# A change to a kernel

A Trainium2 kernel in Tile for eight cores. Each change is traced through the code before it is run; then its result is given, and at the end why.

## The inputs

From the reference program:

~~~python
D_MODEL = 1024
BATCH = 1
SEQ = 512
DEPTH = 2
MEM_LEN = 256
GRID_W = 64
CHUNK = 128
Q_BLOCK = 128
EPS = 1e-6
GM_GROUPS = 4
GM_GROUP_DIM = 128
GM_WIDTH = GM_GROUPS * GM_GROUP_DIM
HEAD_DIM = 64
N_Q_HEADS = 8
N_KV_HEADS = 2
Q_PER_KV = N_Q_HEADS // N_KV_HEADS
ATT_WIDTH = N_Q_HEADS * HEAD_DIM
KV_WIDTH = N_KV_HEADS * HEAD_DIM
ROPE_THETA = 10000.0
MIX_WIDTH = GM_WIDTH + ATT_WIDTH
IN_WIDTH = 2 * GM_WIDTH + ATT_WIDTH + 2 * KV_WIDTH
SPLITS = (GM_WIDTH, 2 * GM_WIDTH, 2 * GM_WIDTH + ATT_WIDTH, 2 * GM_WIDTH + ATT_WIDTH + KV_WIDTH)
X_HEADS = 4
X_HEAD_DIM = D_MODEL // X_HEADS
N_EXPERTS = 16
EC_FACTOR = 2
EXPERT_FF = 1024
kernel_name = 'hybrid_gmlp_gqa_ec_encoder'
_drawn_inputs = setup_float32
def setup_float32(seed: int = 0) -> dict:
    key = jax.random.key(0)
    ks = jax.random.split(key, 24)
    def nrm(k, shape, scale):
        return jax.random.normal(k, shape, jnp.float32) * scale
    def gain(k, shape):
        return 1.0 + 0.05 * jax.random.normal(k, shape, jnp.float32)
    L, D = DEPTH, D_MODEL
    return {
        'x': nrm(ks[0], (BATCH, SEQ, D), 1.0),
        'mem': nrm(ks[1], (BATCH, MEM_LEN, D), 1.0),
        'mix_norm_g': gain(ks[2], (L, D)),
        'w_in': nrm(ks[3], (L, D, IN_WIDTH), D ** -0.5),
        'gm_v_norm_g': gain(ks[4], (L, GM_WIDTH)),
        'gm_w_s': nrm(ks[5], (L, GM_GROUPS, CHUNK, CHUNK), CHUNK ** -0.5),
        'gm_b_s': gain(ks[6], (L, GM_GROUPS, CHUNK)),
        'q_norm_g': gain(ks[7], (L, HEAD_DIM)),
        'k_norm_g': gain(ks[8], (L, HEAD_DIM)),
        'branch_norm_g': gain(ks[9], (L, 2, GM_WIDTH)),
        'w_out': nrm(ks[10], (L, MIX_WIDTH, D), MIX_WIDTH ** -0.5),
        'xattn_norm_g': gain(ks[11], (L, D)),
        'mem_norm_g': gain(ks[12], (D,)),
        'xattn_w_q': nrm(ks[13], (L, D, D), D ** -0.5),
        'xattn_w_kv': nrm(ks[14], (L, D, 2 * D), D ** -0.5),
        'xattn_w_o': nrm(ks[15], (L, D, D), D ** -0.5),
        'ffn_norm_g': gain(ks[16], (L, D)),
        'w_router': nrm(ks[17], (L, D, N_EXPERTS), D ** -0.5),
        'w_gate': nrm(ks[18], (L, N_EXPERTS, D, EXPERT_FF), D ** -0.5),
        'w_up': nrm(ks[19], (L, N_EXPERTS, D, EXPERT_FF), D ** -0.5),
        'w_down': nrm(ks[20], (L, N_EXPERTS, EXPERT_FF, D), EXPERT_FF ** -0.5),
        'final_norm_g': gain(ks[21], (D,)),
    }
def setup_float32(seed=0):
    import zlib
    import numpy as np
    out = dict(_drawn_inputs(seed))
    spreads = {}
    factors = {'xattn_norm_g': 5.971, 'mem_norm_g': 5.861, 'ffn_norm_g': 2.703}
    for name, (base, spread) in spreads.items():
        noise = np.random.default_rng([zlib.crc32(name.encode()), seed]).standard_normal(out[name].shape)
        drawn = base * np.exp(spread * noise) if base else spread * noise
        out[name] = jnp.asarray(drawn.astype(out[name].dtype))
    for name, factor in factors.items():
        out[name] = (out[name] * factor).astype(out[name].dtype)
    return out
def setup_inputs():
    return {k: jnp.asarray(v).astype(jnp.bfloat16) for k, v in setup_float32(0).items()}
~~~

## The kernel

This version passes the check below. Parts that the changes do not touch are left out, as marked.

~~~python
import math
import numpy as np
import concourse.bass as bass
import concourse.tile as tile
from concourse import mybir
D = mybir.dt
F32, F16, BF, F32R = D.float32, D.float16, D.bfloat16, D.float32r
A = mybir.ActivationFunctionType
O = mybir.AluOpType
AX = mybir.AxisListType
G = [list(range(8))]
EPS = 1e-6
P = 128
EXP_SET = "natural_log_exp_and_others"
def input_shard_spec():
    c = ("core_a", "core_b", "hbm")
    return {
        "x": (None, c, None),
        "gm_w_s": (None, None, "hbm", None),
        "gm_b_s": (None, None, "hbm"),
        "w_gate": (None, c, None, None),
        "w_up": (None, c, None, None),
        "w_down": (None, c, None, None),
    }
def _tables():
# ... lines 26 to 30 left out
    C = np.repeat(cs, 2, axis=1).T
    S = np.repeat(sn, 2, axis=1).T.copy()
    S[0::2] *= -1
    rope = np.concatenate([np.tile(C, (2, 1)), np.tile(S, (2, 1))], 1).astype(np.float32)
# ... lines 35 to 38 left out
    i2 = np.tile(np.eye(64, dtype=np.float32), (2, 1))
    u = np.tile(np.triu(np.ones((64, 64), np.float32), 1), (2, 1))
    it = np.tile(np.arange(64, dtype=np.float32), 2)[:, None]
    cst = np.concatenate([ident, perm, blk, i2, u, it], 1).astype(np.float32)
    return rope, cst
def kernel(tc, ins, outs):
# ... lines 45 to 47 left out
    cst_d = nc.inline_tensor(cst_np, name="cst_tab")
    V, S, T, Q = nc.vector, nc.scalar, nc.tensor, nc.sync
    st = {"set": None, "pre": None, "since": []}
    def nosync(frm, to):
        tc.add_manual_dep(frm.ins, to.ins.name, mybir.DependencyInfo(mybir.DependencyClass.NoSync, mybir.DependencyReason.DATA), reason="act table order")
    def use_set(name):
        if st["set"] == name:
            return
        p = S.preload_act_table_set(name)
        for i in st["since"]:
            nosync(p, i)
        if st["pre"] is not None:
            nosync(p, st["pre"])
        st.update(set=name, pre=p, since=[])
    def act(out, in_, func, **kw):
        need = {A.Ln: EXP_SET, A.Exp: EXP_SET, A.Gelu_apprx_tanh: "gelu_apprx_tanh_and_others", A.Silu: "silu_and_others"}.get(func)
        if need:
            use_set(need)
        i = S.activation(out, in_, func, **kw)
        if need:
            nosync(i, st["pre"])
            st["since"].append(i)
        return i
    def mm(out, lhsT, rhs, start, stop, skip=False, **kw):
        return T.matmul(out, lhsT, rhs, start=start, stop=stop, skip_group_check=skip, **kw)
    with (
        tc.sbuf_pool(name="cst", bufs=1) as cp,
        tc.sbuf_pool(name="wts", bufs=1) as wp,
        tc.sbuf_pool(name="exch", bufs=1) as xp,
        tc.sbuf_pool(name="work", bufs=1) as kp,
        tc.psum_pool(name="ps", bufs=8) as pp,
    ):
        pid = nc.partition_id()
        def ps(shape, dtype=F32):
            return pp.tile(shape, dtype, tag="ps", name="ps")
        def wk(shape, dtype, tag, bufs=1):
            return kp.tile(shape, dtype, tag=tag, name=tag, bufs=bufs)
        use_set(EXP_SET)
        x_in = wk([64, 1024], BF, "vt")
        Q.dma_start(out=x_in[:], in_=ins["x"][0, :, :])
        cst = cp.tile([P, 513], F32, name="cst")
        S.dma_start(out=cst[:], in_=cst_d[:, :])
        mem_in = wk([P, 2, 1024], BF, "pt0")
        Q.dma_start(out=mem_in[:], in_=ins["mem"][0].rearrange("(c p) f -> p c f", p=128))
        rope = cp.tile([P, 2, 64], F32, name="rope")
        rope_src = rope_d[:, :].rearrange("p (a t) -> p a t", a=2)
        gls = [cp.tile([64, 128], BF, name="gl0"), cp.tile([64, 128], BF, name="gl1")]
        rows, nrow = {}, [0, 0]
        def gload(name, i, n, eng, parts):
            rows[name] = (i, nrow[i])
            for lo, hi, c0, c1, src, v in parts:
                o = gls[i][nrow[i] + lo : nrow[i] + hi, c0:c1]
                eng.dma_start(out=o if v is None else o.rearrange(v[0], **v[1]), in_=src)
            nrow[i] += n
        def rowsof(ap):
            return ap.rearrange("l (c p) -> (l c) p", p=128)
        gload("mix", 0, 16, S, [(0, 16, 0, 128, rowsof(ins["mix_norm_g"][:, :]), None)])
        gload("mem", 0, 8, S, [(0, 8, 0, 128, ins["mem_norm_g"][:].rearrange("(c p) -> c p", p=128), None)])
        for nm, key in (("qn", "q_norm_g"), ("kn", "k_norm_g")):
            src = ins[key][:, :].unsqueeze(1).broadcast_to([2, 2, 64])
            gload(nm, 0, 2, S, [(0, 2, 0, 128, src, ("l (s p) -> l s p", {"s": 2}))])
        gp = nc.gpsimd
        gp.dma_start(out=rope[:], in_=rope_src[:, :, bass.ds(pid * 64, 64)])
        gload("gv", 0, 8, gp, [(0, 8, 0, 128, rowsof(ins["gm_v_norm_g"][:, :]), None)])
        bn = ins["branch_norm_g"]
        gload("bg", 0, 8, gp, [(4 * l, 4 * l + 4, 0, 128, bn[l, 0, :].rearrange("(c p) -> c p", p=128), None) for l in range(2)])
        gload("ba", 0, 8, gp, [(4 * l, 4 * l + 4, 0, 128, bn[l, 1, :].rearrange("(s c p) -> c s p", s=2, p=64), ("c (s p) -> c s p", {"s": 2})) for l in range(2)])
        gload("xat", 1, 16, gp, [(0, 16, 0, 128, rowsof(ins["xattn_norm_g"][:, :]), None)])
        gload("ffn", 1, 16, gp, [(0, 16, 0, 128, rowsof(ins["ffn_norm_g"][:, :]), None)])
        gload("fin", 1, 8, gp, [(0, 8, 0, 128, ins["final_norm_g"][:].rearrange("(c p) -> c p", p=128), None)])
        NB = 5
        W, todo = {}, []
        def grab(src, n=1024):
            t = wp.tile([P, 8, 1024], BF, tag="w", name="w", bufs=NB)
            for k in range(8):
                Q.dma_start(out=t[:, k, 0:n], in_=src[:, k, :])
            return t
        def kp_(v):
            return v.rearrange("(k p) n -> p k n", p=128)
        def load_out(l):
            t = wp.tile([P, 8, 1024], BF, tag="w", name="w", bufs=NB)
            src = ins["w_out"][l]
            for k in range(4):
                Q.dma_start(out=t[:, k, :], in_=kp_(src)[:, k, :])
            v = src[512:1024, :].rearrange("(s c p) n -> s p c n", s=2, p=64)
            for s in range(2):
                for c in range(2):
                    Q.dma_start(out=t[s * 64 : s * 64 + 64, 4 + 2 * c : 6 + 2 * c, :], in_=v[s][:, 2 * c : 2 * c + 2, :])
            return t
        def load_kv(l):
            t = wp.tile([P, 8, 256], BF, tag="wkv", name="wkv")
            v = ins["xattn_w_kv"][l].rearrange("(k p) (s n) -> p k s n", p=128, s=2)
            for s in range(2):
                Q.dma_start(out=t[:, :, s * 128 : s * 128 + 128], in_=v[:, :, s, bass.ds(pid * 128, 128)])
            return t
        for l in range(2):
            todo += [
                (("qkv", l), lambda l=l: grab(kp_(ins["w_in"][l])[:, :, 1024:1792], n=768)),
                (("uv", l), lambda l=l: grab(kp_(ins["w_in"][l])[:, :, 0:1024])),
                (("out", l), lambda l=l: load_out(l)),
                (("q", l), lambda l=l: grab(kp_(ins["xattn_w_q"][l]))),
                (("o", l), lambda l=l: grab(kp_(ins["xattn_w_o"][l]))),
            ]
            for nm, e in (("w_gate", 0), ("w_up", 0), ("w_gate", 1), ("w_up", 1), ("w_down", 0), ("w_down", 1)):
                todo.append(((nm, e, l), lambda nm=nm, e=e, l=l: grab(kp_(ins[nm][l, e]))))
        def more(n=1):
            for _ in range(n):
                if todo:
                    key, f = todo.pop(0)
                    W[key] = f()
        more(1)
        wkv0 = load_kv(0)
        more(1)
        ws = wk([64, 8, 128], BF, "vp")
        gp.dma_start(out=ws[:], in_=ins["gm_w_s"][:, :, :, :].rearrange("l g i j -> i (l g) j"))
        bs = cp.tile([P, 8, 64], BF, name="bs")
        gp.dma_start(out=bs[:], in_=ins["gm_b_s"][:, :, :].rearrange("l g i -> (l g i)").unsqueeze(0).broadcast_to([P, 512]))
        wr = cp.tile([P, 16, 16], BF, name="wr")
        gp.dma_start(out=wr[:], in_=ins["w_router"][:, :, :].rearrange("l (k p) e -> p (l k) e", p=128))
        more(3)
        id32, blk32 = cst[:, 0:128], cst[:, 256:384]
        i2, upper, iota = cst[:, 384:448], cst[:, 448:512], cst[:, 512:513]
        def const(dtype, src, m, a, name, n=P):
            t = cp.tile([P, n], dtype, name=name)
            V.tensor_scalar(t[:], src[:, 0:n], m, a, op0=O.mult, op1=O.add)
            return t
        idbf = const(BF, id32, 1.0, 0.0, "idbf")
        o1024 = const(F32R, id32, 0.0, 1.0 / 1024, "o1024")
        b64r = const(F32R, blk32, 1.0 / 64, 0.0, "b64r")
        eps = cp.tile([P, 1], F32, name="eps")
        V.memset(eps[:], EPS)
        xT = cp.tile([P, 8, 64], F32, name="xT")
        xps = ps([P, 8, 64], BF)
        for c in range(8):
            T.transpose(xps[:, c, :], x_in[:, c * 128 : c * 128 + 128], idbf[0:64, 0:64])
        V.tensor_copy(xT[:], xps[:])
        gT = [cp.tile([P, 64], F32, name=f"gT{i}") for i in range(2)]
        def gains(i):
            n = nrow[i]
            gps = ps([P, 64], BF)
            T.transpose(gps[:, 0:n], gls[i][0:n, :], idbf[0:n, 0:n])
            V.tensor_copy(gT[i][:, 0:n], gps[:, 0:n])
        gains(0)
        def gain(name, l, n):
            i, a = rows[name]
            return gT[i][:, a + l * n : a + l * n + n]
        def consts2():
            r = {}
            r["id16"] = const(F16, id32, 1.0, 0.0, "id16")
            r["one32"] = const(F32, id32, 0.0, 1.0, "one32", n=64)
            r["blkb"] = const(BF, blk32, 1.0, 0.0, "blkb")
            r["o512"] = const(F32R, id32, 0.0, 1.0 / 512, "o512")
            r["negb"] = const(BF, id32, 0.0, -1.0, "negb")
            r["one16"] = const(F16, id32, 0.0, 1.0, "one16")
            wps = ps([P, 8, 64], BF)
            for i in range(8):
                T.transpose(wps[:, i, :], ws[:, i, :], idbf[0:64, 0:64])
            r["wst"] = cp.tile([P, 8, 64], BF, name="wst")
            V.tensor_copy(r["wst"][:], wps[:])
            return r
        km = [[xp.tile([P, 8, 256], F16, name=f"km{l}{i}") for i in range(2 - l)] for l in range(2)]
        vm = [xp.tile([P, 8, 2, 128], F16, name=f"vm{l}") for l in range(2)]
        ac = [xp.tile([P, 8], F32, name=f"ac{l}") for l in range(2)]
        def exchange(stream, *parts):
            outs_ = [p[0] for p in parts]
            with tc.collective(replica_groups=G, shared_outs=outs_, sems=len(parts), stream=stream) as cc:
                incs = [cc.remote_dma_broadcast_einops(dst, src, remote_sem=s_, **kw) for s_, (dst, src, kw) in zip(cc.sems, parts)]
                for s_, inc, dst in zip(cc.sems, incs, outs_):
                    cc.wait_inc(s_, inc, acquire=[dst])
        def rstd_of(pst, n, tag):
            ln = wk([P, n], F32, tag + "ln")
            act(ln[:], pst, A.Ln, bias=eps[:])
            rs = wk([P, n], F32, tag)
            act(rs[:], ln[:], A.Exp, scale=-0.5)
            return rs
        def col_stats(src, nch, ones):
            sq = wk([P, nch, 64], F32R, "sq", bufs=2)
            S.activation(sq[:], src, A.Square)
            pst = ps([P, 64])
            for c in range(nch):
                mm(pst[:], ones[:], sq[:, c, :], c == 0, c == nch - 1)
            return pst
        def bc(ap, n):
            return ap.unsqueeze(1).broadcast_to([ap.shape[0], n, ap.shape[-1]])
        def gb(g, n=64):
            return g.unsqueeze(2).broadcast_to([g.shape[0], g.shape[1], n])
        def scaled(src, g, nch, ns, tag):
            if ns == 1:
                h = wk([P, nch, 64], F16, tag + "h")
                for a in range(0, nch, 4):
                    V.tensor_tensor(h[:, a : a + 4, :], src[:, a : a + 4, :], gb(g[:, a : a + 4]), op=O.mult)
                return [h]
            xg = wk([P, nch, 64], F32, "xg")
            hi = wk([P, nch, 64], F16, tag + "h")
            lo = wk([P, nch, 64], F16, tag + "l")
            for a in range(0, nch, 4):
                z = slice(a, a + 4)
                V.tensor_tensor(xg[:, z, :], src[:, z, :], gb(g[:, z]), op=O.mult)
                V.tensor_copy(hi[:, z, :], xg[:, z, :])
            for a in range(0, nch, 4):
                z = slice(a, a + 4)
                V.tensor_tensor(lo[:, z, :], xg[:, z, :], hi[:, z, :], op=O.subtract)
            return [hi, lo]
        def split2(src, shape, tag):
            hi, lo = wk(shape, F16, tag), wk(shape, F16, tag + "l")
            V.tensor_copy(hi[:], src)
            V.tensor_tensor(lo[:], src, hi[:], op=O.subtract)
            return [hi, lo]
        def proj(out, lhs, hs, nk=8):
            n = nk * len(hs)
            i = 0
            for h in hs:
                for k in range(nk):
                    mm(out, lhs(k), h[:, k, :], i == 0, i == n - 1)
                    i += 1
        def proj_bank(out, nm, lhs, hs, ks, off=0):
            n = len(hs) * nm * len(ks)
            i = 0
            for h in hs:
                for m in range(nm):
                    for k in ks:
                        mm(out[:, m, :], lhs(m, k), h[:, k - off, :], i == 0, i == n - 1, True)
                        i += 1
        def memory_norm():
            mh = xp.tile([P, 2, 8, 256], F16, tag="x3", name="mh")
            g = gain("mem", 0, 8)
            pst = ps([P, 256])
            for b in range(2):
                pt = ps([P, 4, 2, 128], BF)
                for f in range(4):
                    for c in range(2):
                        fc = b * 4 + f
                        T.transpose(pt[:, f, c, :], mem_in[:, c, fc * 128 : fc * 128 + 128], idbf[:])
                ptv = pt[:].rearrange("p f c n -> p f (c n)")
                sq = wk([P, 4, 256], F32R, "pt1")
                S.activation(sq[:], ptv, A.Square)
                for f in range(4):
                    fc = b * 4 + f
                    mm(pst[:], o1024[:], sq[:, f, :], fc == 0, fc == 7)
                    S.activation(mh[:, 0, fc, :], ptv[:, f, :], A.Copy, scale=g[:, fc : fc + 1])
                    V.scalar_tensor_tensor(mh[:, 1, fc, :], ptv[:, f, :], g[:, fc : fc + 1], mh[:, 0, fc, :], op0=O.mult, op1=O.subtract)
            mrs = rstd_of(pst[:], 256, "mrs")
            pT = ps([P, 2, 128])
            for c in range(2):
                T.transpose(pT[:, c, :], mrs[:, c * 128 : c * 128 + 128], id32)
            mcol = wk([P, 2], F32, "mcol")
            V.tensor_copy(mcol[:], pT[:, :, 0])
            return mh, mrs, mcol
        def memory_kv(l, wkv, mem):
            mh, mrs, mcol = mem
            nh = 2 if l == 0 else 1
            pk = ps([P, 256])
            n = 8 * nh
            for i in range(n):
                mm(pk[:], wkv[:, i % 8, 0:128], mh[:, i // 8, i % 8, :], i == 0, i == n - 1)
            pv = ps([P, 2, 128])
            for c in range(2):
                for i in range(n):
                    mm(pv[:, c, :], mh[:, i // 8, i % 8, c * 128 : c * 128 + 128], wkv[:, i % 8, 128:256], i == 0, i == n - 1)
            if l == 0:
                k32 = wk([P, 256], F32, "rz")
                V.tensor_tensor(k32[:], pk[:], mrs[:], op=O.mult)
                ks = split2(k32[:], [P, 256], "ks")
            else:
                ks = [wk([P, 256], F16, "ks")]
                V.tensor_tensor(ks[0][:], pk[:], mrs[:], op=O.mult)
            vs = wk([P, 2, 128], F16, "vs")
            for c in range(2):
                S.activation(vs[:, c, :], pv[:, c, :], A.Copy, scale=mcol[:, c : c + 1])
            exchange("mem", *[(km[l][i][:], ks[i][:], {"repeat": "R p f -> S p R f"}) for i in range(2 - l)], (vm[l][:], vs[:], {"repeat": "R p c f -> S p R c f"}))
        def layer(l, mid):
            ns = 2 if l == 0 else 1
            AT = F32 if l == 0 else F16
# ... lines 321 to 353 left out
            vva = xp.tile([P, 512], AT, tag="vva", name="vva")
            kva = [xp.tile([P, 512], F16, tag=f"kva{i}", name="kva") for i in range(ns)]
# ... lines 356 to 377 left out
            pgv = ps([P, 4, 64])
            proj_bank(pgv, 4, lambda m, k: wB[:, k, 512 + m * 128 : 640 + m * 128], hs, range(8))
            pgu = ps([P, 4, 64])
            proj_bank(pgu, 4, lambda m, k: wB[:, k, m * 128 : m * 128 + 128], hs, range(8))
            gv = wk([P, 4, 64], F32, "gv")
            V.tensor_tensor(gv[:], pgv[:], bc(rs[:], 4), op=O.mult)
            gu = wk([P, 4, 64], F32, "gu")
            V.tensor_tensor(gu[:], pgu[:], bc(rs[:], 4), op=O.mult)
            act(gv[:], gv[:], A.Gelu_apprx_tanh)
            act(gu[:], gu[:], A.Gelu_apprx_tanh)
            if l == 0:
                C.update(consts2())
                gains(1)
            pgs = col_stats(gv[:], 4, C["o512"])
            rv = rstd_of(pgs[:], 64, "rsv")
            vn = wk([P, 4, 64], AT, "vn")
            V.tensor_tensor(vn[:], gv[:], bc(rv[:], 4), op=O.mult)
            va = xp.tile([P, 8, 256], AT, tag="x1", name="va")
            exchange("va", (va[:], vn[:].rearrange("p g t -> p (g t)"), {"repeat": "R p f -> S p R f"}))
            more(2)
            mid(0)
            ka = kva
            idA = id32 if l == 0 else C["id16"][:]
            pvt = ps([P, 4, 128], AT)
            for j in range(4):
                T.transpose(pvt[:, j, :], vva[:, j * 128 : j * 128 + 128], idA)
            vt = wk([P, 4, 128], AT, "vt")
            V.tensor_copy(vt[:], pvt[:])
            mx = wk([P, 4], BF, "mx")
            dg = wk([P, 4, 128], BF, "dg")
            pt = [wk([P, 4, 256], AT, f"pt{kv}") for kv in range(2)]
            for i in range(2):
                for kv in range(2):
                    h0 = kv * 64
                    sp = ps([P, 512])
# ... lines 413 to 416 left out
            for jp in range(2):
                for kv in range(2):
                    h0 = kv * 64
                    sT = ps([P, 2, 256])
                    for jj in range(2):
                        j = jp * 2 + jj
                        for n, (ki, qi) in enumerate(((0, 0), (0, 1), (1, 0))[: 2 * ns - 1]):
                            mm(sT[:, jj, :], ka[ki][h0 : h0 + 64, j * 128 : j * 128 + 128], qf[qi][h0 : h0 + 64, :, :], jj == 0 and n == 0, False, True)
                    for jj in range(2):
                        for i in range(2):
                            mm(sT[:, jj, i * 128 : i * 128 + 128], C["negb"][:], dg[:, kv * 2 + i, :], False, jj == 1 and i == 1, True)
                    act(pt[kv][:, jp * 2 : jp * 2 + 2, :], sT[:], A.Exp, scale=0.125)
            vp = wk([P, 4, 2, 64], AT, "vp")
            V.tensor_copy(vp[:].rearrange("p g r t -> p r g t"), va[:, bass.ds((pid // 2) * 2, 2), :].rearrange("p r (g t) -> p r g t", g=4))
            pv2 = ps([P, 4, 128], AT)
            for g in range(4):
                T.transpose(pv2[:, g, :], vp[:, g, :, :], idA)
            vs = [wk([P, 4, 128], F16, f"vtk{i}") for i in range(ns)]
            V.tensor_copy(vs[0][:], pv2[:])
            if ns == 2:
                V.tensor_tensor(vs[1][:], pv2[:], vs[0][:], op=O.subtract)
            pmx = ps([P, 4, 64])
            for g in range(4):
                for i, v in enumerate(vs):
                    mm(pmx[:, g, :], v[:, g, :], C["wst"][:, l * 4 + g, :], i == 0, i == ns - 1)
            gm = wk([P, 4, 64], F32, "gm")
            V.tensor_tensor(gm[:], pmx[:], gb(gain("gv", l, 4)), op=O.mult)
            V.tensor_tensor(gm[:], gm[:], bs[:, l * 4 : l * 4 + 4, :], op=O.add)
            V.tensor_tensor(gm[:], gm[:], gu[:], op=O.mult)
            def branch(src, g, k0, tag):
                pb = col_stats(src[:], 4, C["o512"])
                hb = scaled(src, g, 4, ns, "mg" + tag)
                rb = rstd_of(pb[:], 64, "rb" + tag)
                pw = ps([P, 8, 64])
                proj_bank(pw, 8, lambda m, k: W["out", l][:, k, m * 128 : m * 128 + 128], hb, range(k0, k0 + 4), off=k0)
                u = wk([P, 8, 64], F32, "xg")
                V.tensor_tensor(u[:], pw[:], bc(rb[:], 8), op=O.mult)
                V.tensor_tensor(xT[:], xT[:], u[:], op=O.add)
            branch(gm, gain("bg", l, 4), 0, "g")
            po = ps([P, 256])
            pz = ps([P, 256])
            on = C["one32"][:] if l == 0 else C["one16"][:, 0:64]
            for dst, lw in ((pz, lambda j, h: on), (po, lambda j, h: vt[:, j, h : h + 64])):
                for j in range(4):
                    for kv in range(2):
                        h0 = kv * 64
                        mm(dst[h0 : h0 + 64, :], lw(j, h0), pt[kv][:, j, :], j == 0, j == 3)
            rz = wk([P, 256], F32, "rz")
            act(rz[:], pz[:], A.Ln)
            act(rz[:], rz[:], A.Exp, scale=-1.0)
            at = wk([P, 4, 64], F32, "at")
            V.tensor_tensor(at[:].rearrange("p c t -> p (c t)"), po[:], rz[:], op=O.mult)
            branch(at, gain("ba", l, 4), 4, "a")
            more()
            pst = col_stats(xT[:], 8, o1024)
            hs = scaled(xT, gain("xat", l, 8), 8, ns, "h")
            rs = rstd_of(pst[:], 64, "rsx")
            pq2 = ps([P, 8, 64])
            proj_bank(pq2, 8, lambda m, k: W["q", l][:, k, m * 128 : m * 128 + 128], hs, range(8))
            more()
            if ns == 1:
                q2 = [wk([P, 8, 64], F16, "q2")]
                V.tensor_tensor(q2[0][:], pq2[:], bc(rs[:], 8), op=O.mult)
            else:
                q32 = wk([P, 8, 64], F32, "xg")
# ... lines 482 to 527 left out
            def token_stats():
                sqd = wk([P, 8, 128], F32R, "pt1")
                S.activation(sqd[:, :, 0:64], xT[:], A.Square)
                gp.tensor_tensor(sqd[:, :, 64:128], xT[:], xT[:], op=O.mult)
                pcol = ps([P, 2])
                for k in range(8):
                    mm(pcol[:], sqd[:, k, :], o1024[:, 0:2], k == 0, k == 7)
                return rstd_of(pcol[:, 0:1], 1, "rst")
            def token_major(h, dtype, rcol, idt, tag):
                pht = ps([64, 1024], dtype)
                for c in range(8):
                    T.transpose(pht[:, c * 128 : c * 128 + 128], h[:, c, :], idt)
                ht = wk([64, 1024], dtype, tag)
                V.tensor_scalar(ht[:, 0:512], pht[:, 0:512], rcol[0:64, :], None, op0=O.mult)
                S.activation(ht[:, 512:1024], pht[:, 512:1024], A.Copy, scale=rcol[0:64, :])
                return ht
# ... lines 544 to 551 left out
            nmx = wk([P, 1], F32, "nmx")
            V.tensor_reduce(nmx[:], plg[:], axis=AX.X, op=O.max, negate=True)
            V.tensor_tensor(nmx[:], nmx[:], rcol[:], op=O.mult)
            ex = wk([P, 16], F32, "ex")
            sm = wk([P, 1], F32, "sm")
            act(ex[:], plg[:], A.Exp, scale=rcol[:], bias=nmx[:], accum_out=sm[:])
            V.reciprocal(sm[:], sm[:])
            af = wk([P, 8], F32, f"af{l}")
            ev = ex[:].rearrange("p (s e) -> p e s", e=2)
            for o in range(2):
                V.tensor_scalar(af[o * 64 : o * 64 + 64, :], ev[o * 64 : o * 64 + 64, o, :], sm[o * 64 : o * 64 + 64, :], None, op0=O.mult)
            exchange("ac", (ac[l][:], af[:], {"rearrange": "R p S -> S p R"}))
            ht = token_major(hs[0], F16, rcol, C["id16"][:], "vp")
            ha = xp.tile([P, 4, 1024], F16, tag="x2", name="ha")
            exchange("ha", (ha[:], ht[:], {"repeat": "R (j p) f -> S (R p) j f", "sizes": {"j": 4, "p": 16}}))
            acl = ac[l]
            da = wk([P, 8, 64], F32, "qg")
            V.tensor_tensor(da[:], bc(i2, 8), gb(acl[:]), op=O.mult)
            par = ps([P, 512])
            mm(par[:], blk32, da[:].rearrange("p r t -> p (r t)"), True, True)
            ar = wk([P, 512], F32, "qt1")
            S.copy(ar[:], par[:])
            prk = ps([P, 512])
            for R in range(8):
                gt = wk([P, 512], BF, "gt", bufs=4)
                c1 = 64 * R + 64
                V.tensor_scalar(gt[:, 0:c1], ar[:, 0:c1], acl[:, R : R + 1], None, op0=O.is_lt)
                if R < 7:
                    V.tensor_scalar(gt[:, c1:512], ar[:, c1:512], acl[:, R : R + 1], None, op0=O.is_le)
                eq = wk([P, 64], BF, "eq", bufs=4)
                V.scalar_tensor_tensor(eq[:], ar[:, c1 - 64 : c1], acl[:, R : R + 1], upper, op0=O.is_equal, op1=O.mult)
                mm(prk[:], C["blkb"][:], gt[:], R == 0, False, True)
                mm(prk[:, c1 - 64 : c1], C["blkb"][:], eq[:], False, R == 7, True)
            dt_ = wk([P, 512], F16, "gu")
            V.tensor_scalar(dt_[:].rearrange("p (j r q) -> p r j q", j=4, r=8), prk[:].rearrange("p (r j q) -> p r j q", j=4, r=8), iota, None, op0=O.is_equal)
            pdd = ps([P, 4, 128], F16)
            for j in range(4):
                T.transpose(pdd[:, j, :], dt_[:, j * 128 : j * 128 + 128], C["id16"][:])
            dd = wk([P, 4, 128], F16, "gv")
            V.tensor_copy(dd[:], pdd[:])
            xs = wk([P, 8, 128], F16, "vt")
            for hf in range(2):
                pxs = ps([P, 4, 128])
                for c in range(4):
                    dc = hf * 4 + c
                    for j in range(4):
                        mm(pxs[:, c, :], ha[:, j, dc * 128 : dc * 128 + 128], dd[:, j, :], j == 0, j == 3)
                (V.tensor_copy if hf == 0 else S.copy)(xs[:, hf * 4 : hf * 4 + 4, :], pxs[:])
            gsc = wk([P, 512], F32, "qt2")
            gate = wk([P, 1], F32, "gate")
            V.scalar_tensor_tensor(gsc[:], prk[:], iota, ar[:], op0=O.is_equal, op1=O.mult, accum_out=gate[:])
            z = wk([P, 8, 128], F16, "pt1")
            for e in range(2):
                pa_, pu_ = ps([P, 8, 64]), ps([P, 8, 64])
                for dst, w in ((pa_, W["w_gate", e, l]), (pu_, W["w_up", e, l])):
                    proj_bank(dst, 8, lambda m, k: w[:, k, m * 128 : m * 128 + 128], [xs[:, :, e * 64 : e * 64 + 64]], range(8))
                more(2)
                sl = wk([P, 8, 64], F32, "sl")
                act(sl[:], pa_[:], A.Silu)
                V.tensor_tensor(z[:, :, e * 64 : e * 64 + 64], sl[:], pu_[:], op=O.mult)
            y = wk([P, 1024], F16, "pt0")
            pa = xp.tile([P, 2, 8, 256], F16, tag="x1", name="pa")
            pt_ = xp.tile([P, 2, 8, 4, 64], F16, tag="x3", name="pt_")
            for n in range(2):
                py = ps([P, 512])
                for k in range(8):
                    for e in range(2):
                        mm(py[e * 64 : e * 64 + 64, :], z[:, k, e * 64 : e * 64 + 64], W["w_down", e, l][:, k, n * 512 : n * 512 + 512], k == 0, k == 7)
                V.tensor_scalar(y[:, n * 512 : n * 512 + 256], py[:, 0:256], gate[:], None, op0=O.mult)
                S.activation(y[:, n * 512 + 256 : n * 512 + 512], py[:, 256:512], A.Copy, scale=gate[:])
                for c4 in range(4):
# ... lines 623 to 625 left out
                    (V.tensor_copy if c % 2 == 0 else S.copy)(pt_[:, n, :, c4, :], pc[:].rearrange("p (s t) -> p s t", s=8))
            more(2)
            exchange("pa", *[(pa[:, n], pt_[:, n].rearrange("p s c t -> p (s c t)"), {"rearrange": "R p (S f) -> S p R f"}) for n in range(2)])
            psum = ps([P, 512])
            for n in range(2):
                for R in range(8):
                    mm(psum[:, n * 256 : n * 256 + 256], C["id16"][:], pa[:, n, R, :], R == 0, R == 7)
                V.tensor_tensor(xT[:, 4 * n : 4 * n + 4, :], xT[:, 4 * n : 4 * n + 4, :], psum[:, n * 256 : n * 256 + 256].rearrange("p (c t) -> p c t", c=4), op=O.add)
        C, TS, M = {}, {}, {}
        def mid0(i):
            if i == 0:
                M["m"] = memory_norm()
                memory_kv(0, wkv0, M["m"])
                M["w"] = load_kv(1)
                memory_kv(1, M["w"], M["m"])
        layer(0, mid0)
        layer(1, lambda i: None)
        yo = wk([P, 8, 64], F32, "xg")
        V.tensor_tensor(yo[:], xT[:], gb(gain("fin", 0, 8)), op=O.mult)
        rcol = TS["stats"]()
        pht = [ps([64, 512]) for _ in range(2)]
        ysb = wk([64, 1024], BF, "vp")
        oa = wp.tile([64, 2, 8, 512], BF, tag="w", name="w", bufs=NB)
        for n in range(2):
# ... lines 650 to 658 left out
~~~

## The check

Each version is built for the chip and then run in the instruction-level simulator with its race detector on. The run must end, and the outputs must be finite and agree with the reference within bounds. A version can fail by a data race, a semaphore race, a deadlock, NaN or inf, wrong values, a read of memory that it has not written, or a refusal by the build. The simulator fills memory that was never written with NaN and refuses most reads of bytes that still belong to an earlier tile. Tile gives a tile its slot at its first write; tiles of one tag take their slots in the order in which the code first writes them, while other ready work may be reordered; a deadlock over slots is found when the kernel is built.

## Change 1, to the kernel above

~~~diff
--- before.py
+++ after.py
@@ -5,6 +5,7 @@
 from concourse import mybir
 D = mybir.dt
 F32, F16, BF, F32R = D.float32, D.float16, D.bfloat16, D.float32r
+I32 = D.int32
 A = mybir.ActivationFunctionType
 O = mybir.AluOpType
 AX = mybir.AxisListType
@@ -86,13 +87,10 @@
         x_in = wk([64, 1024], BF, "vt")
         Q.dma_start(out=x_in[:], in_=ins["x"][0, :, :])
         cst = cp.tile([P, 513], F32, name="cst")
-        S.dma_start(out=cst[:], in_=cst_d[:, :])
-        mem_in = wk([P, 2, 1024], BF, "pt0")
-        Q.dma_start(out=mem_in[:], in_=ins["mem"][0].rearrange("(c p) f -> p c f", p=128))
         rope = cp.tile([P, 2, 64], F32, name="rope")
         rope_src = rope_d[:, :].rearrange("p (a t) -> p a t", a=2)
-        gls = [cp.tile([64, 128], BF, name="gl0"), cp.tile([64, 128], BF, name="gl1")]
-        rows, nrow = {}, [0, 0]
+        gls = [cp.tile([64, 128], BF, name=f"gl{i}") for i in range(3)]
+        rows, nrow = {}, [0, 0, 0]
         def gload(name, i, n, eng, parts):
             rows[name] = (i, nrow[i])
             for lo, hi, c0, c1, src, v in parts:
@@ -102,25 +100,33 @@
         def rowsof(ap):
             return ap.rearrange("l (c p) -> (l c) p", p=128)
         gload("mix", 0, 16, S, [(0, 16, 0, 128, rowsof(ins["mix_norm_g"][:, :]), None)])
-        gload("mem", 0, 8, S, [(0, 8, 0, 128, ins["mem_norm_g"][:].rearrange("(c p) -> c p", p=128), None)])
+        S.dma_start(out=cst[:], in_=cst_d[:, :])
         for nm, key in (("qn", "q_norm_g"), ("kn", "k_norm_g")):
             src = ins[key][:, :].unsqueeze(1).broadcast_to([2, 2, 64])
-            gload(nm, 0, 2, S, [(0, 2, 0, 128, src, ("l (s p) -> l s p", {"s": 2}))])
+            gload(nm, 1, 2, S, [(0, 2, 0, 128, src, ("l (s p) -> l s p", {"s": 2}))])
         gp = nc.gpsimd
         gp.dma_start(out=rope[:], in_=rope_src[:, :, bass.ds(pid * 64, 64)])
-        gload("gv", 0, 8, gp, [(0, 8, 0, 128, rowsof(ins["gm_v_norm_g"][:, :]), None)])
+        gload("mem", 1, 8, gp, [(0, 8, 0, 128, ins["mem_norm_g"][:].rearrange("(c p) -> c p", p=128), None)])
+        gload("gv", 1, 8, gp, [(0, 8, 0, 128, rowsof(ins["gm_v_norm_g"][:, :]), None)])
         bn = ins["branch_norm_g"]
-        gload("bg", 0, 8, gp, [(4 * l, 4 * l + 4, 0, 128, bn[l, 0, :].rearrange("(c p) -> c p", p=128), None) for l in range(2)])
-        gload("ba", 0, 8, gp, [(4 * l, 4 * l + 4, 0, 128, bn[l, 1, :].rearrange("(s c p) -> c s p", s=2, p=64), ("c (s p) -> c s p", {"s": 2})) for l in range(2)])
-        gload("xat", 1, 16, gp, [(0, 16, 0, 128, rowsof(ins["xattn_norm_g"][:, :]), None)])
-        gload("ffn", 1, 16, gp, [(0, 16, 0, 128, rowsof(ins["ffn_norm_g"][:, :]), None)])
-        gload("fin", 1, 8, gp, [(0, 8, 0, 128, ins["final_norm_g"][:].rearrange("(c p) -> c p", p=128), None)])
+        gload("bg", 1, 8, gp, [(4 * l, 4 * l + 4, 0, 128, bn[l, 0, :].rearrange("(c p) -> c p", p=128), None) for l in range(2)])
+        gload("ba", 1, 8, gp, [(4 * l, 4 * l + 4, 0, 128, bn[l, 1, :].rearrange("(s c p) -> c s p", s=2, p=64), ("c (s p) -> c s p", {"s": 2})) for l in range(2)])
+        gload("xat", 2, 16, gp, [(0, 16, 0, 128, rowsof(ins["xattn_norm_g"][:, :]), None)])
+        gload("ffn", 2, 16, gp, [(0, 16, 0, 128, rowsof(ins["ffn_norm_g"][:, :]), None)])
+        gload("fin", 2, 8, gp, [(0, 8, 0, 128, ins["final_norm_g"][:].rearrange("(c p) -> c p", p=128), None)])
         NB = 5
+        DEPTH = 4
+        sent = []
+        def wload(out, in_):
+            i = Q.dma_start(out=out, in_=in_)
+            if len(sent) >= DEPTH:
+                tc.add_manual_dep(i.ins, sent[-DEPTH].ins.name, mybir.DependencyInfo(mybir.DependencyClass.Sync, mybir.DependencyReason.DATA), reason="bound the weight queue")
+            sent.append(i)
         W, todo = {}, []
         def grab(src, n=1024):
             t = wp.tile([P, 8, 1024], BF, tag="w", name="w", bufs=NB)
             for k in range(8):
-                Q.dma_start(out=t[:, k, 0:n], in_=src[:, k, :])
+                wload(t[:, k, 0:n], src[:, k, :])
             return t
         def kp_(v):
             return v.rearrange("(k p) n -> p k n", p=128)
@@ -128,17 +134,17 @@
             t = wp.tile([P, 8, 1024], BF, tag="w", name="w", bufs=NB)
             src = ins["w_out"][l]
             for k in range(4):
-                Q.dma_start(out=t[:, k, :], in_=kp_(src)[:, k, :])
+                wload(t[:, k, :], kp_(src)[:, k, :])
             v = src[512:1024, :].rearrange("(s c p) n -> s p c n", s=2, p=64)
             for s in range(2):
                 for c in range(2):
-                    Q.dma_start(out=t[s * 64 : s * 64 + 64, 4 + 2 * c : 6 + 2 * c, :], in_=v[s][:, 2 * c : 2 * c + 2, :])
+                    wload(t[s * 64 : s * 64 + 64, 4 + 2 * c : 6 + 2 * c, :], v[s][:, 2 * c : 2 * c + 2, :])
             return t
         def load_kv(l):
-            t = wp.tile([P, 8, 256], BF, tag="wkv", name="wkv")
+            t = wp.tile([P, 8, 256], BF, tag="wkv", name="wkv", bufs=2)
             v = ins["xattn_w_kv"][l].rearrange("(k p) (s n) -> p k s n", p=128, s=2)
             for s in range(2):
-                Q.dma_start(out=t[:, :, s * 128 : s * 128 + 128], in_=v[:, :, s, bass.ds(pid * 128, 128)])
+                wload(t[:, :, s * 128 : s * 128 + 128], v[:, :, s, bass.ds(pid * 128, 128)])
             return t
         for l in range(2):
             todo += [
@@ -155,16 +161,19 @@
                 if todo:
                     key, f = todo.pop(0)
                     W[key] = f()
+        more(2)
+        mem_in = wk([P, 2, 1024], BF, "pt0")
+        wload(mem_in[:], ins["mem"][0].rearrange("(c p) f -> p c f", p=128))
+        wkvs = [load_kv(0)]
         more(1)
-        wkv0 = load_kv(0)
-        more(1)
+        wkvs.append(load_kv(1))
         ws = wk([64, 8, 128], BF, "vp")
         gp.dma_start(out=ws[:], in_=ins["gm_w_s"][:, :, :, :].rearrange("l g i j -> i (l g) j"))
         bs = cp.tile([P, 8, 64], BF, name="bs")
         gp.dma_start(out=bs[:], in_=ins["gm_b_s"][:, :, :].rearrange("l g i -> (l g i)").unsqueeze(0).broadcast_to([P, 512]))
         wr = cp.tile([P, 16, 16], BF, name="wr")
         gp.dma_start(out=wr[:], in_=ins["w_router"][:, :, :].rearrange("l (k p) e -> p (l k) e", p=128))
-        more(3)
+        more(2)
         id32, blk32 = cst[:, 0:128], cst[:, 256:384]
         i2, upper, iota = cst[:, 384:448], cst[:, 448:512], cst[:, 512:513]
         def const(dtype, src, m, a, name, n=P):
@@ -181,13 +190,14 @@
         for c in range(8):
             T.transpose(xps[:, c, :], x_in[:, c * 128 : c * 128 + 128], idbf[0:64, 0:64])
         V.tensor_copy(xT[:], xps[:])
-        gT = [cp.tile([P, 64], F32, name=f"gT{i}") for i in range(2)]
+        gT = [cp.tile([P, 64], F32, name=f"gT{i}") for i in range(3)]
         def gains(i):
             n = nrow[i]
             gps = ps([P, 64], BF)
             T.transpose(gps[:, 0:n], gls[i][0:n, :], idbf[0:n, 0:n])
             V.tensor_copy(gT[i][:, 0:n], gps[:, 0:n])
         gains(0)
+        gains(1)
         def gain(name, l, n):
             i, a = rows[name]
             return gT[i][:, a + l * n : a + l * n + n]
@@ -196,6 +206,12 @@
             r["id16"] = const(F16, id32, 1.0, 0.0, "id16")
             r["one32"] = const(F32, id32, 0.0, 1.0, "one32", n=64)
             r["blkb"] = const(BF, blk32, 1.0, 0.0, "blkb")
+            r["halfb"] = const(BF, blk32, 0.5, 0.0, "halfb")
+            r["upi"] = cp.tile([P, 64], I32, name="upi")
+            V.tensor_copy(r["upi"][:], upper)
+            r["ccon"] = cp.tile([P, 512], BF, name="ccon")
+            for c in range(8):
+                V.memset(r["ccon"][:, c * 64 : c * 64 + 64], c * 0.5)
             r["o512"] = const(F32R, id32, 0.0, 1.0 / 512, "o512")
             r["negb"] = const(BF, id32, 0.0, -1.0, "negb")
             r["one16"] = const(F16, id32, 0.0, 1.0, "one16")
@@ -387,7 +403,7 @@
             act(gu[:], gu[:], A.Gelu_apprx_tanh)
             if l == 0:
                 C.update(consts2())
-                gains(1)
+                gains(2)
             pgs = col_stats(gv[:], 4, C["o512"])
             rv = rstd_of(pgs[:], 64, "rsv")
             vn = wk([P, 4, 64], AT, "vn")
@@ -395,7 +411,6 @@
             va = xp.tile([P, 8, 256], AT, tag="x1", name="va")
             exchange("va", (va[:], vn[:].rearrange("p g t -> p (g t)"), {"repeat": "R p f -> S p R f"}))
             more(2)
-            mid(0)
             ka = kva
             idA = id32 if l == 0 else C["id16"][:]
             pvt = ps([P, 4, 128], AT)
@@ -426,6 +441,29 @@
                         for i in range(2):
                             mm(sT[:, jj, i * 128 : i * 128 + 128], C["negb"][:], dg[:, kv * 2 + i, :], False, jj == 1 and i == 1, True)
                     act(pt[kv][:, jp * 2 : jp * 2 + 2, :], sT[:], A.Exp, scale=0.125)
+            po = ps([P, 256])
+            pz = ps([P, 256])
+            on = C["one32"][:] if l == 0 else C["one16"][:, 0:64]
+            for dst, lw in ((pz, lambda j, h: on), (po, lambda j, h: vt[:, j, h : h + 64])):
+                for j in range(4):
+                    for kv in range(2):
+                        h0 = kv * 64
+                        mm(dst[h0 : h0 + 64, :], lw(j, h0), pt[kv][:, j, :], j == 0, j == 3)
+            rz = wk([P, 256], F32, "rz")
+            act(rz[:], pz[:], A.Ln)
+            act(rz[:], rz[:], A.Exp, scale=-1.0)
+            at = wk([P, 4, 64], F32, "at")
+            V.tensor_tensor(at[:].rearrange("p c t -> p (c t)"), po[:], rz[:], op=O.mult)
+            def branch(src, g, k0, tag):
+                pb = col_stats(src[:], 4, C["o512"])
+                hb = scaled(src, g, 4, ns, "mg" + tag)
+                rb = rstd_of(pb[:], 64, "rb" + tag)
+                pw = ps([P, 8, 64])
+                proj_bank(pw, 8, lambda m, k: W["out", l][:, k, m * 128 : m * 128 + 128], hb, range(k0, k0 + 4), off=k0)
+                u = wk([P, 8, 64], F32, "xg")
+                V.tensor_tensor(u[:], pw[:], bc(rb[:], 8), op=O.mult)
+                V.tensor_tensor(xT[:], xT[:], u[:], op=O.add)
+            mid(0)
             vp = wk([P, 4, 2, 64], AT, "vp")
             V.tensor_copy(vp[:].rearrange("p g r t -> p r g t"), va[:, bass.ds((pid // 2) * 2, 2), :].rearrange("p r (g t) -> p r g t", g=4))
             pv2 = ps([P, 4, 128], AT)
@@ -443,29 +481,7 @@
             V.tensor_tensor(gm[:], pmx[:], gb(gain("gv", l, 4)), op=O.mult)
             V.tensor_tensor(gm[:], gm[:], bs[:, l * 4 : l * 4 + 4, :], op=O.add)
             V.tensor_tensor(gm[:], gm[:], gu[:], op=O.mult)
-            def branch(src, g, k0, tag):
-                pb = col_stats(src[:], 4, C["o512"])
-                hb = scaled(src, g, 4, ns, "mg" + tag)
-                rb = rstd_of(pb[:], 64, "rb" + tag)
-                pw = ps([P, 8, 64])
-                proj_bank(pw, 8, lambda m, k: W["out", l][:, k, m * 128 : m * 128 + 128], hb, range(k0, k0 + 4), off=k0)
-                u = wk([P, 8, 64], F32, "xg")
-                V.tensor_tensor(u[:], pw[:], bc(rb[:], 8), op=O.mult)
-                V.tensor_tensor(xT[:], xT[:], u[:], op=O.add)
             branch(gm, gain("bg", l, 4), 0, "g")
-            po = ps([P, 256])
-            pz = ps([P, 256])
-            on = C["one32"][:] if l == 0 else C["one16"][:, 0:64]
-            for dst, lw in ((pz, lambda j, h: on), (po, lambda j, h: vt[:, j, h : h + 64])):
-                for j in range(4):
-                    for kv in range(2):
-                        h0 = kv * 64
-                        mm(dst[h0 : h0 + 64, :], lw(j, h0), pt[kv][:, j, :], j == 0, j == 3)
-            rz = wk([P, 256], F32, "rz")
-            act(rz[:], pz[:], A.Ln)
-            act(rz[:], rz[:], A.Exp, scale=-1.0)
-            at = wk([P, 4, 64], F32, "at")
-            V.tensor_tensor(at[:].rearrange("p c t -> p (c t)"), po[:], rz[:], op=O.mult)
             branch(at, gain("ba", l, 4), 4, "a")
             more()
             pst = col_stats(xT[:], 8, o1024)
@@ -560,6 +576,7 @@
             ev = ex[:].rearrange("p (s e) -> p e s", e=2)
             for o in range(2):
                 V.tensor_scalar(af[o * 64 : o * 64 + 64, :], ev[o * 64 : o * 64 + 64, o, :], sm[o * 64 : o * 64 + 64, :], None, op0=O.mult)
+            V.tensor_scalar(af[:].bitcast(I32), af[:].bitcast(I32), -2, None, op0=O.bitwise_and)
             exchange("ac", (ac[l][:], af[:], {"rearrange": "R p S -> S p R"}))
             ht = token_major(hs[0], F16, rcol, C["id16"][:], "vp")
             ha = xp.tile([P, 4, 1024], F16, tag="x2", name="ha")
@@ -571,17 +588,25 @@
             mm(par[:], blk32, da[:].rearrange("p r t -> p (r t)"), True, True)
             ar = wk([P, 512], F32, "qt1")
             S.copy(ar[:], par[:])
+            up = wk([P, 8], F32, "up")
+            V.tensor_scalar(up[:].bitcast(I32), acl[:].bitcast(I32), 1, None, op0=O.bitwise_or)
+            thr = wk([P, 8, 64], F32, "qt2")
+            V.tensor_tensor(thr[:].bitcast(I32), gb(acl[:]).bitcast(I32), bc(C["upi"][:], 8), op=O.bitwise_or)
             prk = ps([P, 512])
-            for R in range(8):
-                gt = wk([P, 512], BF, "gt", bufs=4)
+            mm(prk[:], C["blkb"][:], C["ccon"][:], True, False, True)
+            gd = wk([P, 512], BF, "gd")
+            V.tensor_tensor(gd[:], ar[:], thr[:].rearrange("p r t -> p (r t)"), op=O.is_lt)
+            mm(prk[:], C["blkb"][:], gd[:], False, False, True)
+            for n in range(7):
+                R = 7 - n
+                gt = wk([P, 512], BF, "gt", bufs=2)
+                V.tensor_scalar(gt[:, 0 : 64 * R], ar[:, 0 : 64 * R], acl[:, R : R + 1], None, op0=O.is_lt)
+                mm(prk[:, 0 : 64 * R], C["blkb"][:], gt[:, 0 : 64 * R], False, False, True)
+                R = n
+                gu_ = wk([P, 512], BF, "gs", bufs=2)
                 c1 = 64 * R + 64
-                V.tensor_scalar(gt[:, 0:c1], ar[:, 0:c1], acl[:, R : R + 1], None, op0=O.is_lt)
-                if R < 7:
-                    V.tensor_scalar(gt[:, c1:512], ar[:, c1:512], acl[:, R : R + 1], None, op0=O.is_le)
-                eq = wk([P, 64], BF, "eq", bufs=4)
-                V.scalar_tensor_tensor(eq[:], ar[:, c1 - 64 : c1], acl[:, R : R + 1], upper, op0=O.is_equal, op1=O.mult)
-                mm(prk[:], C["blkb"][:], gt[:], R == 0, False, True)
-                mm(prk[:, c1 - 64 : c1], C["blkb"][:], eq[:], False, R == 7, True)
+                S.activation(gu_[:, c1:512], ar[:, c1:512], A.Sign, scale=-1.0, bias=up[:, R : R + 1])
+                mm(prk[:, c1:512], C["halfb"][:], gu_[:, c1:512], False, n == 6, True)
             dt_ = wk([P, 512], F16, "gu")
             V.tensor_scalar(dt_[:].rearrange("p (j r q) -> p r j q", j=4, r=8), prk[:].rearrange("p (r j q) -> p r j q", j=4, r=8), iota, None, op0=O.is_equal)
             pdd = ps([P, 4, 128], F16)
@@ -597,7 +622,7 @@
                     for j in range(4):
                         mm(pxs[:, c, :], ha[:, j, dc * 128 : dc * 128 + 128], dd[:, j, :], j == 0, j == 3)
                 (V.tensor_copy if hf == 0 else S.copy)(xs[:, hf * 4 : hf * 4 + 4, :], pxs[:])
-            gsc = wk([P, 512], F32, "qt2")
+            gsc = wk([P, 512], BF, "gd")
             gate = wk([P, 1], F32, "gate")
             V.scalar_tensor_tensor(gsc[:], prk[:], iota, ar[:], op0=O.is_equal, op1=O.mult, accum_out=gate[:])
             z = wk([P, 8, 128], F16, "pt1")
@@ -606,7 +631,7 @@
                 for dst, w in ((pa_, W["w_gate", e, l]), (pu_, W["w_up", e, l])):
                     proj_bank(dst, 8, lambda m, k: w[:, k, m * 128 : m * 128 + 128], [xs[:, :, e * 64 : e * 64 + 64]], range(8))
                 more(2)
-                sl = wk([P, 8, 64], F32, "sl")
+                sl = wk([P, 8, 64], F32, "qg")
                 act(sl[:], pa_[:], A.Silu)
                 V.tensor_tensor(z[:, :, e * 64 : e * 64 + 64], sl[:], pu_[:], op=O.mult)
             y = wk([P, 1024], F16, "pt0")
@@ -635,9 +660,9 @@
         def mid0(i):
             if i == 0:
                 M["m"] = memory_norm()
-                memory_kv(0, wkv0, M["m"])
-                M["w"] = load_kv(1)
-                memory_kv(1, M["w"], M["m"])
+                memory_kv(0, wkvs[0], M["m"])
+            if i == 1:
+                memory_kv(1, wkvs[1], M["m"])
         layer(0, mid0)
         layer(1, lambda i: None)
         yo = wk([P, 8, 64], F32, "xg")
~~~

### Trace

1. Hunks in order.
   - `I32` is defined.
   - The `cst` load on the scalar queue follows `mix`. `gls` and `gT` grow to three tiles, and `qn`, `kn`, `mem`, `gv`, `bg`, `ba` move to index 1, `xat`, `ffn`, `fin` to index 2.
   - `wload` ties each weight DMA to the fourth previous one. `wkv` gets `bufs=2`.
   - The `mem_in` load (tag "pt0") moves after `more(2)`, and `load_kv(1)` moves to the prologue.
   - `gains(1)` is called early and `gains(2)` in layer 0.
   - `consts2` gains `halfb`, `upi`, `ccon`.
   - `mid(0)` moves from before the attention scores to after `at`. The `po`/`pz` block and `branch` move up.
   - The low bit of `af` is cleared. Ranking is rewritten with `up`, `thr`, `gd`, `gt`, `gs`, and `gsc` moves to tag "gd" in BF16.
   - `sl` moves to tag "qg".
   - `memory_kv(1)` moves to `mid0(1)`.

2. Gains. Index 0 holds 16 rows. Index 1 holds 2+2+8+8+8+8 = 36. Index 2 holds 16+16+8 = 40. All are at most 64, so `gls[i][0:n, :]` covers only written rows. Is `gT[1]` written before `gain("mem", 0, 8)`? `gains(1)` runs in the prologue, and `gains(2)` precedes the first use of `xat`. Names resolve through `rows[name]`, so the moved indices follow. qk_norm is left out; nothing printed contradicts this.

3. `wload`. In `nosync(p, i)` the first argument is the instruction that waits. So `tc.add_manual_dep(i.ins, sent[-DEPTH].ins.name, ...)` makes the new DMA wait. The first four sends have no edge; send 4 waits for send 0, send 5 for send 1, and so on. Every added edge points backward in code, so these edges alone close no cycle. The dependency class is Sync, so it is a completion wait, which matters because the Trainium skill's DMA page says queue order does not order completion.

4. Weight slots. The prologue takes 2+1+2 = 5 tiles of tag "w" with `NB = 5`: qkv, uv, out, q, o. This is the same set as 1+1+3 before. The two `wkv` tiles have two slots. The next `more(2)` in layer 0 needs the qkv and uv slots, whose readers come earlier in the layer. No obstacle here.

5. Ranking values. After `bitwise_and` with -2 each affinity has low bit 0.
   - Diagonal block: `thr` is `acl` or'ed with `upper` as int, so `ar < thr` means ar <= acl where p < t and ar < acl elsewhere. That equals the old is_lt plus eq·upper.
   - Below: n=0 gives R=7, columns 0:448; n=3 gives R=4, columns 0:256; n=6 gives R=1, columns 0:64.
   - Above: n=0 gives columns 64:512, n=3 gives 256:512, n=6 gives 448:512. `up - ar` cannot be zero, since `up` is odd and `ar` even in the last bit. Sign gives ±1, and half of it summed over 64 partitions needs +32 per R.
   - `ccon` column block c holds c·0.5, and 64 of these give 32c, with c values of R below c. At c=7, 3.5 is exact in BF16.

   The count agrees with the old one, apart from affinities that differed only in the cleared bit.

6. Ranking bank. The first matmul, on `ccon`, has start True over all 512 columns, one 2 KiB bank. All later ones accumulate. Stop falls at n == 6 on 448:512, the same columns the old code closed. Operands `halfb`, `blkb`, `gd`, `gt`, `gs` are all BF16. No fault in the sums.

7. Tags "qt2", "gd", "qg". `thr` is [P,8,64] F32, 2 KiB, the size of the old `gsc`; its reader is the `gd` compare. `gsc` then takes "gd" after the matmul has read it, and its accumulator `gate` stays F32. `sl` takes "qg" after `da`, whose reader is the `par` matmul. Each earlier tenant has its last reader earlier in code, so these reuses close.

8. `mid(1)`. Is it called? No printed line calls it, but lines 482 to 527 are left out and the `i` argument with `if i == 0` already suggests a second call. It is left open and not counted.

9. The move of `mid(0)`, tag by tag. `memory_norm` uses work tags "pt1" (`sq`), "mrsln", "mrs" and "mcol", and reads `mem_in`, which holds "pt0". `wk` defaults to `bufs=1`, so "pt0" has one slot. Attention uses `pt = [wk([P, 4, 256], AT, f"pt{kv}") for kv in range(2)]`, so `pt[0]` also takes "pt0". Who comes first in code?
   - `mem_in` is written by `wload(mem_in[:], ...)` in the prologue and takes the slot.
   - `act(pt[kv][:, jp * 2 : jp * 2 + 2, :], sT[:], A.Exp, scale=0.125)` with kv=0, jp=0 is the first write of `pt[0]`. It must wait for `mem_in` to be released.
   - Release needs every accessor of `mem_in`: the 16 `T.transpose(pt[:, f, c, :], mem_in[...], idbf[:])` in `memory_norm`, now called after `at`.

   Before the change those transposes preceded the scores, so the slot was free in time.

10. Can the scheduler pull the transposes forward? The `mem_in` transposes only need `mem_in`, `idbf` and a PSUM tile. The two PSUM tiles carry tag "ps", and tiles of one tag are first written in code order. Code order is now: sT tiles, `pz`, `po` (by first matmul), then the `memory_norm` tile. The first write of `pz` is `mm(dst[h0 : h0 + 64, :], lw(j, h0), pt[kv][:, j, :], ...)` with kv=0, j=0, which reads `pt[0]`. So: `pt[0]` waits for the transposes, the transposes wait behind `pz` in tag "ps", and `pz` waits for `pt[0]`. That is a cycle, whatever the eight PSUM slots hold.

11. Does a second chain exist without relying on `pz`? The b=1 transposes write a "ps" tile that follows `pst` in first-write order. `pst` is first written by `mm(pst[:], o1024[:], sq[:, f, :], ...)`, which needs `sq`, tag "pt1", one slot. `pt[1]` is first written earlier in code and releases that slot only after the `pz` and `po` matmuls read it. Each of those accumulation blocks also reads `pt[0]` in the alternating kv loop. So the b=1 transposes wait for `pt[0]` again. The cycle closes a second way.

12. Could `pt[0]` get another slot? The hunk leaves its tag and `bufs` alone, and `mem_in` still says `wk([P, 2, 1024], BF, "pt0")`. The other moved shared tag, "rz", closes: attention's `rz` is read by `at` before `memory_kv` writes `k32`.

13. Weighing. The arithmetic of the ranking holds, the gain rows are covered, and the weight queue edges point backward. The unseen `mid(1)` would matter only later. The slot cycle on "pt0" is met in layer 0 on every schedule, and slots are settled when the kernel is built. The forecast is a deadlock over slots, reported at build time, before any value is computed.

Verdict before the run: it deadlocks (chance of passing: 4 in 100).

### Result

The version deadlocked.

~~~text
concourse.bass_interp.DeadlockException: Deadlock detected!
Tile pt0_701 (needed by I-730, InstActivation from kernel.py::67) is waiting for a slot of tag 'pt0' (without tag= or offset=, a tile's tag is its name) of pool 'work' (bufs=1); all of that tag's slots are held by pt0_156.
Tile w_1109 (needed by I-1110, InstDMACopy from kernel.py::121) is waiting for a slot of tag 'w' (without tag= or offset=, a tile's tag is its name) of pool 'wts' (bufs=5); all of that tag's slots are held by w_161, w_179, w_188, w_674, w_683.
If the tiles on a line above must be live at the same time, raise bufs= for their tag or give some of them another tag.
Core 0, ins I-769, InstMatmult from kernel.py::73 deadlocked waiting for instruction I-730, InstActivation from kernel.py::67 to complete in instruction I-769
Core 0, ins I-770, InstMatmult from kernel.py::73 deadlocked waiting for instruction I-769, InstMatmult from kernel.py::73 to start in instruction I-770
Core 0, ins I-771, InstMatmult from kernel.py::73 deadlocked waiting for instruction I-730, InstActivation from kernel.py::67 to complete in instruction I-771
Core 0, ins I-771, InstMatmult from kernel.py::73 deadlocked waiting for instruction I-769, InstMatmult from kernel.py::73 to start in instruction I-771
Core 0, ins I-773, InstMatmult from kernel.py::73 deadlocked waiting for instruction I-772, InstMatmult from kernels/tile_own_77
~~~

## Trying a fix

Steps 9 and 10 found this: pt0_156 is `mem_in`, pt0_701 is `pt[0]`, and I-730 is its `Exp`. The tag "w" line follows from it: w_1109 needs w_161, `w_out`, whose `branch` readers come later. `mem_in` needs a slot that attention leaves alone; `vm[1]`'s is idle until `memory_kv(1)`.

~~~diff
--- before.py
+++ after.py
@@ -163,5 +163,5 @@
                     W[key] = f()
         more(2)
-        mem_in = wk([P, 2, 1024], BF, "pt0")
+        mem_in = xp.tile([P, 2, 1024], BF, tag="vm1", name="mem_in")
         wload(mem_in[:], ins["mem"][0].rearrange("(c p) f -> p c f", p=128))
         wkvs = [load_kv(0)]
@@ -223,5 +223,5 @@
             return r
         km = [[xp.tile([P, 8, 256], F16, name=f"km{l}{i}") for i in range(2 - l)] for l in range(2)]
-        vm = [xp.tile([P, 8, 2, 128], F16, name=f"vm{l}") for l in range(2)]
+        vm = [xp.tile([P, 8, 2, 128], F16, tag=f"vm{l}", name=f"vm{l}") for l in range(2)]
         ac = [xp.tile([P, 8], F32, name=f"ac{l}") for l in range(2)]
         def exchange(stream, *parts):
~~~

`pt[0]` now finds "pt0" free, and "pt1" passes from attention to `sq` in code order. Both tenants of "vm1" take 4096 bytes per partition, so no space is added. The peers' writes to `vm[1]` must wait for the transposes of `mem_in`, which precede `memory_kv(1)`. The main risks are the unprinted call of `mid(1)`, the longer life of `mh` in "x3", and a fault in the new ranking that the deadlock hid. Chance of passing: 75 in 100.

The patched version passed the check.

The passing run confirms that taking `mem_in` off "pt0" ends the deadlock, and that `sq` can stay on "pt1". It was not run on a chip. The patch cures the fault and keeps the later `mid(0)`. It gives up the free slot of `vm[1]`: a peer's push there now waits until this core has transposed `mem_in`. "`w_1109` needs w_161" is an inference: the message lists five holders and singles out none. The explicit tag on `vm` changes nothing: by the message's own rule, a tile without `tag=` has its name as its tag.

## Why change 1 failed

The rule is Tile's: a slot of a tag frees only after all accessors of its tile, and tiles of one tag are first written in code order. `mem_in` and `pt[0]` shared one slot, and the change put the last readers of `mem_in`, the transposes, behind code that needs `pt[0]`. The "ps" order kept them there.

In the original kernel `mid(0)` stood before the scores, so `mem_in` was finished first.

On a chip. The build stops while the instructions are being ordered, so no program exists and nothing reaches a chip.

The trace in hindsight. Step 9 decided it, matching `mem_in` with `pt[0]` on tag "pt0", and step 10 closed the cycle through "ps". The message settles the slot pair; the "ps" link rests on Tile's order rule, since the message does not print it. Step 11's chain passes through `pt[0]` too, and the patched version, which leaves `sq` on "pt1", passes. That pass also bears out the ranking of steps 5 and 6. Steps 2 and 8 touched left-out lines; on step 8, the readers of `km[1]` and `vm[1]` are among the left-out lines, and the pass makes it very likely that both get written, so that `mid(1)` is called there.

To carry over. When a call is moved later past other code, list every tile it is the last to use, and check whether a tile that needs such a tile's slot is first written by code it now follows, and whether that code must run before the call can.
